# A change to a kernel

A Trainium2 kernel in Tile for eight cores. Each change is traced through the code before it is run; then its result is given, and at the end why.

## The inputs

From the reference program:

~~~python
D_MODEL = 1024
BATCH = 1
SEQ = 2048
DEPTH = 1
D_MIX = D_MODEL
ATTN_HEAD_DIM = 64
ATTN_HEADS = (D_MIX // 2) // ATTN_HEAD_DIM
ATTN_WIDTH = ATTN_HEADS * ATTN_HEAD_DIM
DILATED_PATTERNS = ((128, 1), (512, 4), (2048, 16))
ALIBI_MAX_BIAS = 8.0
HGRN_KEY_DIM = 128
HGRN_VAL_DIM = 128
HGRN_HEADS = (D_MIX - ATTN_WIDTH) // HGRN_VAL_DIM
HGRN_WIDTH = HGRN_HEADS * HGRN_VAL_DIM
HGRN_FDIM = HGRN_HEADS * HGRN_KEY_DIM
HGRN_CHUNK = 64
IN_SPLITS = (ATTN_WIDTH, ATTN_WIDTH, ATTN_WIDTH, HGRN_FDIM, HGRN_FDIM, HGRN_FDIM, HGRN_WIDTH, HGRN_WIDTH)
D_IN = 3 * ATTN_WIDTH + 3 * HGRN_FDIM + 2 * HGRN_WIDTH
N_EXPERTS = 16
CAPACITY_FACTOR = 2
D_FF_EXPERT = D_MODEL
NORM_EPS = 1e-6
NEG_INF = -1e30
kernel_name = "hybrid_dilated_attn_hgrn2_ecmoe"
_drawn_inputs = setup_float32
def setup_float32(seed: int = 0) -> dict:
    key = jax.random.key(0)
    ks = jax.random.split(key, 16)
    f32 = jnp.float32
    nrm = lambda k, shape, fan_in: jax.random.normal(k, shape, f32) * (fan_in ** -0.5)
    gain = lambda k, shape: 1.0 + 0.02 * jax.random.normal(k, shape, f32)
    return {
        "x": jax.random.normal(ks[0], (BATCH, SEQ, D_MODEL), f32),
        "norm1_w": gain(ks[1], (DEPTH, D_MODEL)),
        "w_in": nrm(ks[2], (DEPTH, D_MODEL, D_IN), D_MODEL),
        "attn_q_norm_w": gain(ks[3], (DEPTH, ATTN_HEAD_DIM)),
        "attn_k_norm_w": gain(ks[4], (DEPTH, ATTN_HEAD_DIM)),
        "hgrn_lb_fwd": 1.0 + 0.1 * jax.random.normal(ks[5], (DEPTH + 1, HGRN_FDIM), f32),
        "hgrn_lb_bwd": 1.0 + 0.1 * jax.random.normal(ks[6], (DEPTH + 1, HGRN_FDIM), f32),
        "hgrn_out_norm_w": gain(ks[7], (DEPTH, HGRN_VAL_DIM)),
        "w_out": nrm(ks[8], (DEPTH, D_MIX, D_MODEL), D_MIX),
        "norm2_w": gain(ks[9], (DEPTH, D_MODEL)),
        "w_router": nrm(ks[10], (DEPTH, D_MODEL, N_EXPERTS), D_MODEL),
        "w_expert_gate": nrm(ks[11], (DEPTH, N_EXPERTS, D_MODEL, D_FF_EXPERT), D_MODEL),
        "w_expert_up": nrm(ks[12], (DEPTH, N_EXPERTS, D_MODEL, D_FF_EXPERT), D_MODEL),
        "w_expert_down": nrm(ks[13], (DEPTH, N_EXPERTS, D_FF_EXPERT, D_MODEL), D_FF_EXPERT),
    }
def setup_float32(seed=0):
    import zlib
    import numpy as np
    out = dict(_drawn_inputs(seed))
    spreads = {}
    factors = {'norm1_w': 3.321,
     'attn_q_norm_w': 8.0,
     'attn_k_norm_w': 8.0,
     'hgrn_lb_fwd': 8.0,
     'hgrn_lb_bwd': 8.0,
     'hgrn_out_norm_w': 4.904,
     'norm2_w': 3.984}
    for name, (base, spread) in spreads.items():
        noise = np.random.default_rng([zlib.crc32(name.encode()), seed]).standard_normal(out[name].shape)
        drawn = base * np.exp(spread * noise) if base else spread * noise
        out[name] = jnp.asarray(drawn.astype(out[name].dtype))
    for name, factor in factors.items():
        out[name] = (out[name] * factor).astype(out[name].dtype)
    return out
def setup_inputs():
    return {k: jnp.asarray(v).astype(jnp.bfloat16) for k, v in setup_float32(0).items()}
~~~

## The kernel

This version passes the check below. Parts that the changes do not touch are left out, as marked.

~~~python
import numpy as np
import concourse.bass as bass
import concourse.tile as tile
from concourse import mybir
from concourse.kernels.custom_comms import mesh
F32 = mybir.dt.float32
BF = mybir.dt.bfloat16
HF = mybir.dt.float16
I32 = mybir.dt.int32
U32 = mybir.dt.uint32
AF = mybir.ActivationFunctionType
OP = mybir.AluOpType
# ... lines 13 to 16 left out
S = 2048
NB = 16
KC = 8
# ... lines 20 to 28 left out
def kernel(tc, ins, outs):
    nc = tc.nc
    pid = nc.partition_id()
    par = pid % 2
# ... lines 33 to 35 left out
    with es:
        const = es.enter_context(tc.sbuf_pool(name="const", bufs=1))
        longp = es.enter_context(tc.sbuf_pool(name="longp", bufs=1))
        mid = es.enter_context(contextlib.ExitStack())
        mp = mid.enter_context(tc.sbuf_pool(name="mp", bufs=1))
        pr_ = es.enter_context(contextlib.ExitStack())
        wts = pr_.enter_context(tc.sbuf_pool(name="wts", bufs=1, side="right"))
        psA = es.enter_context(tc.psum_pool(name="psA", bufs=4))
        psS = es.enter_context(tc.psum_pool(name="psS", bufs=2))
        psC = es.enter_context(tc.psum_pool(name="psC", bufs=2))
        def pA(name="pa"):
            return psA.tile([128, 512], F32, name=name, tag="a")
        def pS(name="pss"):
            return psS.tile([128, 512], F32, name=name, tag="s")
        def pC(name="pcc"):
            return psC.tile([128, 512], F32, name=name, tag="c")
        onesb = const.tile([128, 128], BF, name="onesb")
        onesh = const.tile([128, 128], HF, name="onesh")
# ... lines 54 to 56 left out
        nc.gpsimd.affine_select(out=ijh[:, 0, :], in_=onesh[:], pattern=[[-1, 128]], compare_op=OP.is_equal,
                                fill=0.0, base=0, channel_multiplier=1)
        nc.gpsimd.affine_select(out=ijh[:, 1, :], in_=onesh[:], pattern=[[1, 128]], compare_op=OP.is_equal,
                                fill=0.0, base=-127, channel_multiplier=1)
        identh = ijh[:, 0, :]
# ... lines 62 to 65 left out
        epst = const.tile([128, 1], F32, name="epst")
# ... lines 67 to 78 left out
        def load_w(name, off, n, eng):
            t = wts.tile([128, KC, n], BF, name="wr_" + name)
            src = w_in[0].rearrange("(k p) c -> p k c", p=128)
# ... lines 82 to 101 left out
        with nc.allow_non_contiguous_dma(reason="small"):
            nc.gpsimd.dma_start(out=lbr[:, 0, :], in_=ins["hgrn_lb_fwd"][:, bass.ds(head * 128, 128)].rearrange("l p -> p l"))
            nc.gpsimd.dma_start(out=lbr[:, 1, :], in_=ins["hgrn_lb_bwd"][:, bass.ds(head * 128, 128)].rearrange("l p -> p l"))
        n1f = const.tile([128, KC], F32, name="n1f")
        nc.vector.tensor_copy(n1f[:], n1[:])
        act = mp
        hg = mp
        kT = act.tile([128, S], HF, name="kT")
        qT = act.tile([128, S], HF, name="qT")
        vT = act.tile([128, S], HF, name="vT")
        qh = hg.tile([128, S], HF, name="qh")
        qp = hg.tile([128, S], HF, name="qp")
        kh = hg.tile([128, S], HF, name="kh")
# ... lines 115 to 121 stand in the diff
        xo = woutp.tile([128, 2, 1024], BF, name="xo")
        hT = wts.tile([128, KC, S], HF, name="hT")
        rden = act.tile([128, S], BF, name="rden")
        num = act.tile([128, S], F32, name="num")
        qkr, msr = rden[:].bitcast(HF), num
        ss = const.tile([128, NB], F32, name="ss")
        rr = const.tile([128, NB], F32, name="rr")
        hpool = pr_.enter_context(tc.sbuf_pool(name="hpool", bufs=3, side="right"))
        tmp = pr_.enter_context(tc.sbuf_pool(name="tmp", bufs=2, side="right"))
        sqj = longp.tile([128, 1024], BF, name="sqj")
        wex = {}
        def load_expert(pool, e, nm):
            t = pool.tile([128, KC, 1024], BF, name=f"we_{nm}{e}")
            nc.sync.dma_start(out=t[:], in_=ins["w_expert_" + nm][0, e].rearrange("(k p) c -> p k c", p=128))
            wex[nm, e] = t
        wqkh = wts.tile([128, KC, 128], HF, name="wqkh")
        wvh = wts.tile([128, KC, 128], HF, name="wvh")
# ... lines 139 to 141 left out
        def scale_w(dst, src):
            n = src.shape[2]
            nc.vector.tensor_tensor(dst, src, n1[:].rearrange("p (k o) -> p k o", o=1).to_broadcast([128, KC, n]), OP.mult)
        def normalise(xt_, sscol, rcol, dst):
            nc.scalar.activation(sqj[:], xt_[:], AF.Square, accum_out=sscol)
            nc.vector.tensor_scalar(rcol, sscol, 1.0 / 1024, EPS, OP.mult, OP.add)
            nc.gpsimd.tensor_tensor(rcol, rcol, mhalf[:], OP.pow)
            nc.vector.tensor_scalar(dst, xt_[:], rcol, None, OP.mult)
        def transpose_block(h, dst, perm, eng):
            pt = psA.tile([128, KC, 128], HF, name="ptr", tag="a")
            for kc in range(KC):
                nc.tensor.transpose(pt[:, kc, :], h[:, kc * 128:(kc + 1) * 128], perm)
            if eng == 0:
                nc.scalar.activation(dst, pt[:], AF.Copy)
            else:
                nc.vector.tensor_copy(dst, pt[:])
# ... lines 158 to 174 left out
        def gate_consts():
            nc.vector.tensor_copy(lbt[:], lbr[:, bass.ds(par, 1), :].rearrange("p a b -> p (a b)"))
            nc.vector.tensor_tensor(lbd[:], lbt[:, 1:2], lbt[:, 0:1], OP.subtract)
            nc.scalar.activation(oml[:], lbd[:], AF.Tanh, scale=0.5)
            nc.vector.tensor_scalar(oml[:], oml[:], 0.5, 0.5, OP.mult, OP.add)
            nc.vector.tensor_scalar(omlh[:, 0:1], oml[:], -0.5, None, OP.mult)
            nc.vector.tensor_scalar(omlh[:, 1:2], oml[:], 0.5, None, OP.mult)
            nc.vector.tensor_scalar(fb[:], oml[:], -0.5, 1.0, OP.mult, OP.add)
            nc.vector.memset(bones[:], 0.0)
            nc.vector.memset(bones[0:64, 0:64], 1.0 / 64)
            nc.vector.memset(bones[64:128, 64:128], 1.0 / 64)
        bpool = mp
        slt = const.tile([128, 8], F32, name="slt")
        slope = const.tile([128, 1], F32, name="slope")
        dist = bpool.tile([128, 256], F32, name="dist")
        dneg = bpool.tile([128, 256], F32, name="dneg")
# ... lines 191 to 196 stand in the diff
                nc.sync.dma_start(out=wqk[64:128, 0:1], in_=ins["attn_k_norm_w"][0].rearrange("(p o) -> p o", o=1))
# ... lines 198 to 203 stand in the diff
                    nc.gpsimd.memset(v_[:, u * 512:(u + 1) * 512], 0.0)
            for t_ in (kT, vT):
                v_ = t_[64:65, :].bitcast(F32)
# ... lines 207 to 212 stand in the diff
            for l in range(7):
                B = 1 << l
                nb = 64 // B
                m = mask[:, 128 + 64 * l: 192 + 64 * l].rearrange("p (b t) -> p b t", t=B)
                nc.gpsimd.affine_select(out=m, in_=m, pattern=[[-2 * B, nb], [0, B]], compare_op=OP.is_ge,
                                        fill=0.0, base=0, channel_multiplier=1)
# ... lines 219 to 224 stand in the diff
            nc.gpsimd.iota(dist[:], pattern=[[1, 256]], base=-64, channel_multiplier=-1, allow_small_or_imprecise_dtypes=True)
            nc.vector.tensor_scalar(dneg[:], dist[:], -1.0, None, OP.mult)
            nc.vector.tensor_tensor(dneg[:], dneg[:], dist[:], OP.min)
            nc.gpsimd.affine_select(out=dneg[:], in_=dneg[:], pattern=[[1, 256]], compare_op=OP.is_ge,
                                    fill=-1e30, base=0, channel_multiplier=-1)
            nc.gpsimd.affine_select(out=dneg[:], in_=dneg[:], pattern=[[-1, 256]], compare_op=OP.is_ge,
                                    fill=-1e30, base=128, channel_multiplier=1)
            for d in (1, 4, 16):
                b = bpool.tile([128, 256], BF, name=f"bias{d}")
                nc.vector.tensor_scalar(b[:], dneg[:], slope[:], float(d), OP.mult, OP.mult)
                bias[d] = b
            nc.vector.tensor_scalar(wqkf[0:64], wqk[0:64, 0:1], 0.125, None, OP.mult)
            nc.vector.tensor_copy(wqkf[64:128], wqk[64:128, 0:1])
        sso = longp.tile([128, 2], F32, name="sso")
# ... lines 239 to 244 stand in the diff
                gate_consts()
            if j == 2:
                scale_w(wfh, wraw["f"][:])
            if j == 3:
                scale_w(whq, wraw["hq"][:])
                scale_w(whi, wraw["hi"][:])
        for c in range(4):
            cs = slice(c * 512, (c + 1) * 512)
            nxt = list(range(4 * c + 4, min(NB, 4 * c + 8)))
            p = proj(wfh, c)
            th = tmp.tile([128, 512], F32, name="th", tag="th")
            nc.scalar.activation(th[:], p[:], AF.Tanh, scale=0.5)
            if nxt:
                block(nxt[0])
            nc.vector.tensor_scalar(kh[:, cs], th[:], omlh[:, 0:1], omlh[:, 1:2], OP.mult, OP.add)
            nc.vector.tensor_scalar(fl[0][:, cs], th[:], omlh[:, 1:2], fb[:], OP.mult, OP.add)
            p = proj(whq, c)
            nc.scalar.activation(qh[:, cs], p[:], AF.Silu)
            if nxt:
                block(nxt[1])
            if c == 0:
                scale_w(wqkh[:, :, 0:64], wraw["q"][:])
                scale_w(wqkh[:, :, 64:128], wraw["k"][:])
                scale_w(wvh[:, :, 0:64], wraw["v"][:])
                scale_w(wvh[:, :, 64:128], wraw["v"][:])
            nc.vector.tensor_tensor(qp[:, cs], qh[:, cs], fl[0][:, cs], OP.mult)
            pv = pA("pv")
            for jj in range(4):
                j = 4 * c + jj
                for kc in range(KC):
                    nc.tensor.matmul(pv[:, jj * 128:(jj + 1) * 128], hT[:, kc, j * 128:(j + 1) * 128], whi[:, kc, :],
                                     start=(kc == 0), stop=(kc == KC - 1))
            nc.scalar.activation(vh[:, 4 * c:4 * c + 4, :].rearrange("p a b -> p (a b)"), pv[:], AF.Copy)
# ... lines 278 to 290 stand in the diff
            nc.vector.tensor_copy(qkr[:, cs], p[:])
# ... lines 292 to 329 stand in the diff
        _dbg(tc, "kh0", kh[:])
        _dbg(tc, "f7", fl[7][:])
        pr_.close()
# ... lines 333 to 433 stand in the diff
                    pt = psS.tile([128, 8, 128], HF, name="pvt", tag="s")
                    for i in range(8):
                        ti = g * 8 + i
                        r, n = ti // npr, ti % npr
                        nc.tensor.transpose(pt[:, i, :], vv[:, r, n * 128:(n + 1) * 128], identh)
                    nc.scalar.activation(vd[d][:, g * 8:(g + 1) * 8, :], pt[:, :, 0:66], AF.Copy)
                    yield
            tiles = {}
            for d in (1, 4, 16):
                L = S // d
                npr = L // 128
                tl = []
                for r in range(d):
                    for n in range(npr):
                        lo, hi = max(0, 128 * n - 64), min(L, 128 * n + 192)
                        tl.append((r, n, lo, hi, lo - (128 * n - 64)))
                tiles[d] = tl
            mx = {}
            for d in (16, 4, 1):
# ... lines 453 to 457 left out
                while i < NB:
# ... lines 459 to 461 left out
                    while len(grp) < per and i + len(grp) < NB:
# ... lines 463 to 467 left out
                        grp.append(o)
# ... lines 469 to 472 left out
                    bb = bias[d][:, c0:c0 + w].rearrange("p (o b) -> p o b", o=1).to_broadcast([128, n, w])
                    nc.tensor.matmul(pv, identb[:], bb, start=True, stop=False, skip_group_check=True)
                    for gi, ti in enumerate(grp):
                        r, nn, lo, hi, _ = tl[ti]
                        nc.tensor.matmul(pv[:, gi, :], sub(qT, d, r, nn * 128, nn * 128 + 128), sub(kT, d, r, lo, hi),
                                         start=False, stop=True, skip_group_check=True)
                    if n == 1:
                        o = mx[d][:, grp[0]:grp[0] + 1]
                    else:
                        st = grp[1] - grp[0]
                        o = mx[d][:, grp[0]:grp[-1] + 1:st]
# ... lines 484 to 501 stand in the diff
            e4 = mpool.tile([128, 4], BF, name="e4")
            e4f = mpool.tile([128, 4], F32, name="e4f")
            nc.vector.tensor_reduce(e4f[:], identb[:].rearrange("p (b r) -> p r b", r=4), AX.X, OP.add)
            nc.vector.tensor_copy(e4[:], e4f[:])
            r1 = mpool.tile([128, 16, 16], BF, name="r1")
            nc.vector.tensor_tensor(r1[:], mx[1][:].rearrange("p (j o) -> p j o", o=1).to_broadcast([128, 16, 16]),
                                    e1[:].rearrange("p (o r) -> p o r", o=1).to_broadcast([128, 16, 16]), OP.mult)
            r4 = mpool.tile([128, 4, 4, 4], BF, name="r4")
            m4v = mx[4][:].rearrange("p (r n) -> p n r", n=4)
            for n in range(4):
                nc.vector.tensor_tensor(r4[:, n], m4v[:, n:n + 1, :].to_broadcast([128, 4, 4]),
                                        e4[:].rearrange("p (a o) -> p a o", o=1).to_broadcast([128, 4, 4]), OP.mult)
            pj = pS("pj")
            for j in range(16):
                nc.tensor.matmul(pj[:, 0:16], bs1[:, 128 - 8 * j:256 - 8 * j], r1[:, j, :], start=(j == 0), stop=(j == 15))
            pj4 = pC("pj4")
            for n in range(4):
                nc.tensor.matmul(pj4[:, 0:16], bs4[:, 128 - 32 * n:256 - 32 * n], r4[:, n].rearrange("p a b -> p (a b)"),
# ... lines 520 to 528 stand in the diff
                for i in range(4):
                    nc.tensor.matmul(pr[:, i * 128:(i + 1) * 128], mz[:, g * 4 + i, :], identb[:], start=True, stop=True)
                nc.scalar.activation(qT[64:65, :].rearrange("p (i r) -> p r i", r=16)[:, g * 4:(g + 1) * 4, :],
                                     pr[64:65, :].rearrange("p (r i) -> p r i", r=4), AF.Copy, scale=-1.0)
            _dbg(tc, "qT2", qT[:])
            yield
            first = True
            for d in (16, 4, 1):
                tl = tiles[d]
                npr = NB // d
                acc = {}
                started = {}
                def flush(ci, d=d):
                    nonlocal first
                    p = acc.pop(ci)
                    if d == 16:
                        dst = num[0:65, :].rearrange("p (l r) -> p r l", r=16)[:, 4 * ci:4 * ci + 4, :]
                        src = p[0:65, :].rearrange("p (r l) -> p r l", r=4)
                    elif d == 4:
                        dst = num[0:65, :].rearrange("p (l r) -> p r l", r=4)[:, ci, :]
                        src = p[0:65, :]
                    else:
                        dst = num[0:65, ci * 512:(ci + 1) * 512]
                        src = p[0:65, :]
                    if d == 16:
# ... lines 554 to 559 stand in the diff
                    grp = list(range(i, i + per))
                    i += per
                    ps = pS("psB_")
                    offs = []
                    off = 0
                    for ti in grp:
                        offs.append(off)
                        off += tl[ti][3] - tl[ti][2]
                    first_mm = True
                    for gi, ti in enumerate(grp):
                        r, nn, lo, hi, c0 = tl[ti]
                        w = hi - lo
                        nc.tensor.matmul(ps[:, offs[gi]:offs[gi] + w], identb[:], bias[d][:, c0:c0 + w], start=first_mm, stop=False,
                                         skip_group_check=True)
                        first_mm = False
                    for gi, ti in enumerate(grp):
                        r, nn, lo, hi, c0 = tl[ti]
                        w = hi - lo
                        nc.tensor.matmul(ps[:, offs[gi]:offs[gi] + w], sub(kT, d, r, nn * 128, nn * 128 + 128), sub(qT, d, r, lo, hi),
# ... lines 579 to 581 left out
                    for gi, ti in enumerate(grp):
# ... lines 583 to 585 left out
                        while a < hi:
                            g0 = r * L + a
                            ci = g0 // 512
# ... lines 589 to 595 left out
                            nc.tensor.matmul(acc[ci][0:65, cc0:cc0 + b - a], vd[d][:, ti, 0:65],
                                             pt[:, offs[gi] + a - lo:offs[gi] + b - lo], start=st, stop=True, skip_group_check=True)
                            a = b
                        for ci in sorted(acc):
                            end = (ci + 1) * 512
                            if d == 1:
                                last = min(NB - 1, 4 * ci + 4)
                            else:
                                last = 4 * ci + 3
                            if ti >= last:
                                flush(ci)
                    yield
        def merge(a, b, na, nb):
            pend = [a, b]
            while pend:
                for g_, n_ in ((a, na), (b, nb)):
# ... lines 612 to 644 stand in the diff
        mxp = mxs.enter_context(tc.sbuf_pool(name="mxp", bufs=1, reuse_waits="tile"))
        mixT = mxp.tile([128, 8, 256], HF, name="mixT")
        gA = ghA[:].rearrange("p (h two) t -> p h two t", two=2)
        oS = mxp.tile([128, 4, 256], F32, name="oS")
        nc.vector.tensor_tensor(oS[:], gA[:, :, 0, :], gA[:, :, 1, ::-1], OP.add)
        sqo = mxp.tile([128, 4, 256], BF, name="sqo")
        nc.scalar.activation(sqo[:], oS[:], AF.Square)
        ones128 = tl_.tile([128, 128], BF, name="ones128")
        nc.gpsimd.memset(ones128[:], 1.0 / 128)
        wonf = tl_.tile([128, 1], F32, name="wonf")
        nc.vector.tensor_copy(wonf[:], won[:])
        ro = mxp.tile([128, 4, 256], F32, name="ro")
        for u in range(2):
            p = pA("pmo")
            nc.tensor.matmul(p[:], ones128[:], sqo[:, 2 * u:2 * u + 2, :].rearrange("p a b -> p (a b)"), start=True, stop=True)
            rv = ro[:, 2 * u:2 * u + 2, :].rearrange("p a b -> p (a b)")
            nc.scalar.activation(rv, p[:], AF.Ln, bias=epst[:])
            nc.scalar.activation(rv, rv, AF.Exp, scale=-0.5)
        nc.vector.scalar_tensor_tensor(oS[:], oS[:], wonf[:], ro[:], OP.mult, OP.mult)
# ... lines 664 to 687 left out
        pl = pA("pl")
# ... lines 689 to 749 left out
        nc.gpsimd.affine_select(out=ut[:], in_=onesb[:], pattern=[[1, 128]], compare_op=OP.is_gt, fill=0.0, base=0,
                                channel_multiplier=-1)
        zer = tl_.tile([128, 16], F32, name="zer")
        nc.vector.memset(zer[:], 0.0)
        def prefix(src, nm):
# ... lines 755 to 762 left out
            pos = tl_.tile([128, 2, 16], F32, name="pos" + nm)
# ... lines 764 to 766 left out
        posb, _ = prefix(sel[:, 1].rearrange("p e j -> p (e j)"), "b")
        _, inca = prefix(sel[:, 0].rearrange("p e j -> p (e j)"), "a")
# ... lines 769 to 775 left out
        pos, _ = prefix(keep[:].rearrange("p e j -> p (e j)"), "k")
# ... lines 777 to 789 left out
        ohp = es.enter_context(tc.sbuf_pool(name="ohp", bufs=4, reuse_waits="tile"))
        idx = tl_.tile([128, 2, 2], U32, name="idx")
        idxs = tl_.tile([128, 2, 2], U32, name="idxs")
        gate = tl_.tile([128, 2, 2], F32, name="gate")
# ... lines 794 to 811 left out
        gp = es.enter_context(tc.sbuf_pool(name="gp", bufs=2, reuse_waits="tile"))
# ... lines 813 to 834 left out
        def down(e, dh):
# ... lines 836 to 839 left out
                    nc.tensor.matmul(p[:], hid[e][:, f, hf * 128:(hf + 1) * 128], wex["down", e][:, f, dh * 512:(dh + 1) * 512],
                                     start=(f == 0), stop=(f == 7))
# ... lines 842 to 871 left out
        xpl = es.enter_context(tc.sbuf_pool(name="xpl", bufs=3, side="right", reuse_waits="tile"))
# ... lines 873 to 879 left out
~~~

## The check

Each version is built for the chip and then run in the instruction-level simulator with its race detector on. The run must end, and the outputs must be finite and agree with the reference within bounds. A version can fail by a data race, a semaphore race, a deadlock, NaN or inf, wrong values, a read of memory that it has not written, or a refusal by the build. The simulator fills memory that was never written with NaN and refuses most reads of bytes that still belong to an earlier tile. Tile gives a tile its slot at its first write; tiles of one tag take their slots in the order in which the code first writes them, while other ready work may be reordered; a deadlock over slots is found when the kernel is built.

## Change 1, to the kernel above

~~~diff
--- before.py
+++ after.py
@@ -115,7 +115,6 @@
         fl = [hg.tile([128, S >> l], F32, name=f"f{l}") for l in range(8)]
         vh = hg.tile([128, NB, 128], HF, name="vh")
         woutp = longp
-        wout = woutp.tile([128, 8, 1024], BF, name="wout")
         wgt = wts.tile([128, KC, 512], BF, name="wgt")
         wrt = woutp.tile([128, KC, 16], BF, name="wrt")
         n2b = woutp.tile([128, 1024], BF, name="n2b")
@@ -191,6 +190,9 @@
         bias = {}
         mask = bpool.tile([128, 576], HF, name="mask")
         wqkf = const.tile([128, 1], F32, name="wqkf")
+        def after_x(*aps):
+            for ap in aps:
+                nc.gpsimd.tensor_copy(ap, rr[0:1, NB - 1:NB])
         def consts_a():
             with nc.allow_non_contiguous_dma(reason="small"):
                 nc.sync.dma_start(out=wqk[0:64, 0:1], in_=ins["attn_q_norm_w"][0].rearrange("(p o) -> p o", o=1))
@@ -198,6 +200,9 @@
                 nc.sync.dma_start(out=won[:], in_=ins["hgrn_out_norm_w"][0].rearrange("(p o) -> p o", o=1))
             nc.gpsimd.affine_select(out=identb[:], in_=onesb[:], pattern=[[-1, 128]], compare_op=OP.is_equal,
                                     fill=0.0, base=0, channel_multiplier=1)
+            for t_ in (kT, qT, vT):
+                v_ = t_[64:65, :].bitcast(F32)
+                after_x(v_[:, 0:1], v_[:, 512:513])
             for t_ in (kT, qT, vT):
                 v_ = t_[64:128, :].bitcast(F32)
                 for u in range(2):
@@ -207,6 +212,7 @@
                 for u in range(2):
                     nc.gpsimd.memset(v_[:, u * 512:(u + 1) * 512], ONE_PAIR)
         def consts_b():
+            after_x(mask[0:1, 0:1])
             nc.gpsimd.memset(mask[:], 1.0)
             nc.gpsimd.affine_select(out=mask[:, 0:128], in_=mask[:, 0:128], pattern=[[-1, 128]], compare_op=OP.is_equal,
                                     fill=0.0, base=0, channel_multiplier=1)
@@ -219,6 +225,7 @@
                 nc.gpsimd.affine_select(out=m, in_=m, pattern=[[2 * B, nb], [0, B]], compare_op=OP.is_ge,
                                         fill=0.0, base=B - 1, channel_multiplier=-1)
         def consts_c():
+            after_x(slt[0:1, 0:1], dist[0:1, 0:1])
             for i in range(8):
                 nc.gpsimd.memset(slt[:, i:i + 1], 2.0 ** (-(i + 1)))
             nc.vector.tensor_copy(slope[:], slt[:, bass.ds(pid, 1)])
@@ -239,6 +246,132 @@
         rro = longp.tile([128, 2], F32, name="rro")
         hTo = wts.tile([128, KC, 256], HF, name="hTo")
         wgh = wgt[:].bitcast(HF)
+        at5 = [hg.tile([128, 8, 64], HF, name=f"at5{h}") for h in range(2)]
+        at6 = [hg.tile([128, 8, 64], HF, name=f"at6{h}") for h in range(2)]
+        bs1 = mp.tile([128, 256], BF, name="bs1")
+        bs4 = mp.tile([128, 256], BF, name="bs4")
+        mz = mp.tile([128, 16, 128], BF, name="mz")
+        def consts_d():
+            for t_ in at5 + at6:
+                v_ = t_[:].rearrange("p a b -> p (a b)").bitcast(F32)
+                after_x(v_[0:1, 0:1])
+                nc.gpsimd.memset(v_, 0.0)
+            for u in range(2):
+                v_ = mz[:].rearrange("p a b -> p (a b)").bitcast(F32)[:, u * 512:(u + 1) * 512]
+                after_x(v_[0:1, 0:1])
+                nc.gpsimd.memset(v_, 0.0)
+            after_x(bs1[0:1, 0:1], bs4[0:1, 0:1])
+            nc.gpsimd.memset(bs1[:], 1.0)
+            nc.gpsimd.affine_select(out=bs1[:], in_=bs1[:], pattern=[[-16, 256]], compare_op=OP.is_ge, fill=0.0,
+                                    base=16 * 128, channel_multiplier=1)
+            nc.gpsimd.affine_select(out=bs1[:], in_=bs1[:], pattern=[[16, 256]], compare_op=OP.is_ge, fill=0.0,
+                                    base=15 - 16 * 128, channel_multiplier=-1)
+            nc.gpsimd.memset(bs4[:], 1.0)
+            nc.gpsimd.affine_select(out=bs4[:], in_=bs4[:], pattern=[[-4, 256]], compare_op=OP.is_ge, fill=0.0,
+                                    base=4 * 128, channel_multiplier=1)
+            nc.gpsimd.affine_select(out=bs4[:], in_=bs4[:], pattern=[[4, 256]], compare_op=OP.is_ge, fill=0.0,
+                                    base=3 - 4 * 128, channel_multiplier=-1)
+        sbA = longp.tile([128, 8, 256], BF, name="sbA")
+        spool = mid.enter_context(tc.sbuf_pool(name="spool", bufs=8))
+        atp = mid.enter_context(tc.sbuf_pool(name="atp", bufs=2))
+        vd = {}
+        mpool = mp
+        state = {}
+        def hgrn(h, pH):
+            if h == 0:
+                state["f"] = spool.tile([128, 128], F32, name="stf", tag="stf", bufs=3)
+                nc.vector.memset(state["f"][:], 0.0)
+                state["h"] = spool.tile([128, 128], BF, name="sth", tag="sth")
+                nc.vector.memset(state["h"][:], 0.0)
+            if True:
+                hs = slice(h * 1024, (h + 1) * 1024)
+                atd = atp.tile([128, 8, 128], HF, name="atd", tag="atd")
+                atl = []
+                for g in range(2):
+                    pd = pH("pd")
+                    for i in range(4):
+                        c = h * 8 + g * 4 + i
+                        ts_ = slice(c * 128, (c + 1) * 128)
+                        nc.tensor.matmul(pd[:, i * 128:(i + 1) * 128], kh[:, ts_], qh[:, ts_], start=True, stop=True)
+                    nc.vector.tensor_tensor(atd[:, g * 4:(g + 1) * 4, :], pd[:].rearrange("p (c t) -> p c t", t=128),
+                                            mask[:, 0:128].rearrange("p (o t) -> p o t", o=1).to_broadcast([128, 4, 128]), OP.mult)
+                    yield
+                for l in range(7):
+                    B = 1 << l
+                    pl = pH("plev")
+                    for i in range(8):
+                        ts_ = slice((h * 8 + i) * 128, (h * 8 + i + 1) * 128)
+                        qv = qp[:, ts_].rearrange("p (b two t) -> p b two t", two=2, t=B)[:, :, 1, :]
+                        nc.tensor.matmul(pl[:, i * 64:(i + 1) * 64].rearrange("p (b t) -> p b t", t=B), kh[:, ts_], qv,
+                                         start=True, stop=True)
+                    qv = qp[:, hs].rearrange("p (b two t) -> p b two t", two=2, t=B)[:, :, 1, :]
+                    kv = kh[:, hs].rearrange("p (b two t) -> p b two t", two=2, t=B)[:, :, 0, :]
+                    nblk = 1024 // (2 * B)
+                    w = 1024 >> l
+                    fv = fl[l][:, h * w:(h + 1) * w].rearrange("p (b two) -> p b two", two=2)
+                    nc.vector.tensor_tensor(qv, qv, fv[:, :, 0:1].to_broadcast([128, nblk, B]), OP.mult)
+                    nc.gpsimd.tensor_tensor(kv, kv, fv[:, :, 1:2].to_broadcast([128, nblk, B]), OP.mult)
+                    plv = pl[:].rearrange("p (c t) -> p c t", t=64)
+                    if l < 5:
+                        at = atp.tile([128, 8, 64], HF, name="at", tag=f"at{l}")
+                        nc.vector.tensor_tensor(at[:], plv, mask[:, 128 + 64 * l:192 + 64 * l].rearrange("p (o t) -> p o t", o=1)
+                                                .to_broadcast([128, 8, 64]), OP.mult)
+                    elif l == 5:
+                        at = at5[h]
+                        nc.scalar.activation(at[0:32, :, 0:32], plv[0:32, :, 0:32], AF.Copy)
+                        nc.scalar.activation(at[64:96, :, 32:64], plv[64:96, :, 32:64], AF.Copy)
+                    else:
+                        at = at6[h]
+                        nc.scalar.activation(at[0:64], plv[0:64], AF.Copy)
+                    atl.append(at)
+                    yield
+                pkt = pH("pkt")[:].bitcast(HF).rearrange("p (c t) -> p c t", t=128)
+                for i in range(8):
+                    nc.tensor.transpose(pkt[:, i, :], kh[:, (h * 8 + i) * 128:(h * 8 + i + 1) * 128], identh)
+                ktk = atp.tile([128, 8, 128], HF, name="ktk", tag="ktk", bufs=1)
+                nc.scalar.activation(ktk[:], pkt, AF.Copy)
+                yield
+                for g in range(2):
+                    pu = pH("pu")
+                    for i in range(4):
+                        c = h * 8 + g * 4 + i
+                        nc.tensor.matmul(pu[:, i * 128:(i + 1) * 128], ktk[:, g * 4 + i, :], vh[:, c, :], start=True, stop=True)
+                    yield
+                    po = pH("po")
+                    for i in range(4):
+                        c = h * 8 + g * 4 + i
+                        ts_ = slice(c * 128, (c + 1) * 128)
+                        oc = po[:, i * 128:(i + 1) * 128]
+                        nc.tensor.matmul(oc, vh[:, c, :], atd[:, g * 4 + i, :], start=(i == 0), stop=False, skip_group_check=True)
+                        for l in range(7):
+                            B = 1 << l
+                            o = oc.rearrange("p (b two t) -> p b two t", two=2, t=B)[:, :, 1, :]
+                            nc.tensor.matmul(o, vh[:, c, :], atl[l][:, g * 4 + i, :].rearrange("p (b t) -> p b t", t=B),
+                                             start=False, stop=False, skip_group_check=True)
+                        nc.tensor.matmul(oc, state["h"][:], qp[:, ts_], start=False, stop=True, skip_group_check=True)
+                        if c < NB - 1:
+                            prv = state["f"]
+                            stf = state["f"] = spool.tile([128, 128], F32, name="stf", tag="stf", bufs=3)
+                            nc.vector.scalar_tensor_tensor(stf[:], prv[:], fl[7][:, c:c + 1], pu[:, i * 128:(i + 1) * 128],
+                                                           OP.mult, OP.add)
+                            sth = state["h"] = spool.tile([128, 128], BF, name="sth", tag="sth")
+                            nc.scalar.activation(sth[:], stf[:], AF.Copy)
+                        yield
+                    for u in range(2):
+                        j = h * 4 + g * 2 + u
+                        pos = par * (7 - 2 * j) + j
+                        nc.scalar.activation(sbA[:, bass.ds(pos, 1), :].rearrange("p a b -> p (a b)"), po[:, u * 256:(u + 1) * 256], AF.Copy)
+                    yield
+        def take(g_, n_):
+            for _ in range(n_):
+                next(g_, None)
+        h0 = hgrn(0, pC)
+        sg = longp.tile([128, 4, 256], HF, name="sg")
+        def qk_norm(cs):
+            nc.scalar.activation(msr[:, cs], msr[:, cs], AF.Ln, bias=epst[:])
+            nc.scalar.activation(msr[:, cs], msr[:, cs], AF.Exp, scale=-0.5)
+            nc.vector.scalar_tensor_tensor(kT[0:64, cs], qkr[64:128, cs], wqkf[64:128], msr[64:128, cs], OP.mult, OP.mult)
+            nc.vector.scalar_tensor_tensor(qT[0:64, cs], qkr[0:64, cs], wqkf[0:64], msr[0:64, cs], OP.mult, OP.mult)
         for j in range(4):
             block(j)
             if j == 1:
@@ -278,13 +411,33 @@
             if nxt:
                 block(nxt[2])
             if c == 2:
-                for t_ in (xo[0:1, 0, 0:1], wgt[0:1, 0, 0:1], wout[0:1, 0, 0:1], wrt[0:1, 0, 0:1], n2b[0:1, 0:1]):
+                for t_ in (xo[0:1, 0, 0:1], wgt[0:1, 0, 0:1], wrt[0:1, 0, 0:1], n2b[0:1, 0:1]):
                     nc.gpsimd.tensor_copy(t_, xts[NB - 1][0:1, 0:1])
                 nc.sync.dma_start(out=xo[:], in_=x[0, bass.ds(pid * 256, 256), :].rearrange("(t p) d -> p t d", p=128))
                 nc.sync.dma_start(out=wgt[:], in_=w_in[0].rearrange("(k p) c -> p k c", p=128)[:, :, 3584:4096])
-                nc.sync.dma_start(out=wout[:], in_=ins["w_out"][0].rearrange("(k p) c -> p k c", p=128))
                 nc.sync.dma_start(out=wrt[:], in_=ins["w_router"][0].rearrange("(k p) c -> p k c", p=128))
                 nc.sync.dma_start(out=n2b[:], in_=ins["norm2_w"][0:1, :].to_broadcast([128, 1024]))
+            for l in range(7):
+                w = 512 >> l
+                src = fl[l][:, c * w:(c + 1) * w].rearrange("p (b two) -> p b two", two=2)
+                nc.vector.tensor_tensor(fl[l + 1][:, c * (w // 2):(c + 1) * (w // 2)], src[:, :, 0], src[:, :, 1], OP.mult)
+            if c == 3:
+                for t in range(2):
+                    h = hpool.tile([128, 1024], HF, name="h", tag="h")
+                    normalise(xo[:, t, :], sso[:, t:t + 1], rro[:, t:t + 1], h[:])
+                    transpose_block(h, hTo[:, :, t * 128:(t + 1) * 128], identh, 1)
+                scale_w(wgh, wgt[:])
+                take(h0, 6)
+                for g2 in range(2):
+                    p = pA("pg")
+                    for u in range(2):
+                        hh = g2 * 2 + u
+                        for kc in range(KC):
+                            nc.tensor.matmul(p[:, u * 256:(u + 1) * 256], wgh[:, kc, hh * 128:(hh + 1) * 128], hTo[:, kc, :],
+                                             start=(kc == 0), stop=(kc == KC - 1))
+                    nc.scalar.activation(sg[:, 2 * g2:2 * g2 + 2, :].rearrange("p a b -> p (a b)"), p[:], AF.Silu)
+                nc.scalar.preload_act_table_set("natural_log_exp_and_others")
+                qk_norm(slice(0, 1536))
             p = proj(wqkh, c)
             sq = tmp.tile([128, 512], BF, name="sq", tag="sq")
             nc.scalar.activation(sq[:], p[:], AF.Square)
@@ -292,38 +445,18 @@
             if nxt:
                 block(nxt[3])
             p = proj(wvh, c)
-            nc.scalar.activation(vT[0:64, cs], p[0:64, :], AF.Copy)
             pm = pS("pms")
             nc.tensor.matmul(pm[:], bones[:], sq[:], start=True, stop=True)
             nc.scalar.activation(msr[:, cs], pm[:], AF.Copy)
-            for l in range(7):
-                w = 512 >> l
-                src = fl[l][:, c * w:(c + 1) * w].rearrange("p (b two) -> p b two", two=2)
-                nc.vector.tensor_tensor(fl[l + 1][:, c * (w // 2):(c + 1) * (w // 2)], src[:, :, 0], src[:, :, 1], OP.mult)
-            if c == 0:
+            if c == 3:
+                qk_norm(cs)
+            nc.scalar.activation(vT[0:64, cs], p[0:64, :], AF.Copy)
+            if c == 2:
+                consts_b()
+                consts_d()
                 consts_a()
-            if c == 1:
-                consts_b()
-            if c == 3:
                 consts_c()
-                for t in range(2):
-                    h = hpool.tile([128, 1024], HF, name="h", tag="h")
-                    normalise(xo[:, t, :], sso[:, t:t + 1], rro[:, t:t + 1], h[:])
-                    transpose_block(h, hTo[:, :, t * 128:(t + 1) * 128], identh, 1)
-                scale_w(wgh, wgt[:])
-        sg = longp.tile([128, 4, 256], HF, name="sg")
-        for g2 in range(2):
-            p = pA("pg")
-            for u in range(2):
-                hh = g2 * 2 + u
-                for kc in range(KC):
-                    nc.tensor.matmul(p[:, u * 256:(u + 1) * 256], wgh[:, kc, hh * 128:(hh + 1) * 128], hTo[:, kc, :],
-                                     start=(kc == 0), stop=(kc == KC - 1))
-            nc.scalar.activation(sg[:, 2 * g2:2 * g2 + 2, :].rearrange("p a b -> p (a b)"), p[:], AF.Silu)
-        nc.scalar.activation(msr[:], msr[:], AF.Ln, bias=epst[:])
-        nc.scalar.activation(msr[:], msr[:], AF.Exp, scale=-0.5)
-        nc.vector.scalar_tensor_tensor(qT[0:64, :], qkr[0:64, :], wqkf[0:64], msr[0:64, :], OP.mult, OP.mult)
-        nc.vector.scalar_tensor_tensor(kT[0:64, :], qkr[64:128, :], wqkf[64:128], msr[64:128, :], OP.mult, OP.mult)
+                take(h0, 6)
         _dbg(tc, "qT", qT[:])
         _dbg(tc, "kT", kT[:])
         _dbg(tc, "vh", vh[:])
@@ -333,101 +466,20 @@
         wpool1 = es.enter_context(tc.sbuf_pool(name="wpool1", bufs=1, side="right", reuse_waits="tile"))
         w0s = es.enter_context(contextlib.ExitStack())
         wpool0 = w0s.enter_context(tc.sbuf_pool(name="wpool0", bufs=1, side="right", reuse_waits="tile"))
-        for pl_, e_, nm_ in ((wpool0, 0, "gate"), (wpool0, 0, "up"), (wpool0, 0, "down"), (wpool1, 1, "gate")):
-            load_expert(pl_, e_, nm_)
-        sbA = longp.tile([128, 8, 256], BF, name="sbA")
-        spool = mid.enter_context(tc.sbuf_pool(name="spool", bufs=8))
-        atp = mid.enter_context(tc.sbuf_pool(name="atp", bufs=2))
-        ptp = mid.enter_context(tc.sbuf_pool(name="ptp", bufs=3))
-        stf = hg.tile([128, 128], F32, name="stf")
-        vd = {}
-        mpool = mp
-        def hgrn():
-            nc.vector.memset(stf[:], 0.0)
-            sth = spool.tile([128, 128], BF, name="sth", tag="sth")
-            nc.vector.memset(sth[:], 0.0)
-            for h in range(2):
-                hs = slice(h * 1024, (h + 1) * 1024)
-                atd = atp.tile([128, 8, 128], HF, name="atd", tag="atd")
-                atl = []
-                for g in range(2):
-                    pd = pA("pd")
-                    for i in range(4):
-                        c = h * 8 + g * 4 + i
-                        ts_ = slice(c * 128, (c + 1) * 128)
-                        nc.tensor.matmul(pd[:, i * 128:(i + 1) * 128], kh[:, ts_], qh[:, ts_], start=True, stop=True)
-                    nc.vector.tensor_tensor(atd[:, g * 4:(g + 1) * 4, :], pd[:].rearrange("p (c t) -> p c t", t=128),
-                                            mask[:, 0:128].rearrange("p (o t) -> p o t", o=1).to_broadcast([128, 4, 128]), OP.mult)
-                    yield
-                for l in range(7):
-                    B = 1 << l
-                    pl = pA("plev")
-                    for i in range(8):
-                        ts_ = slice((h * 8 + i) * 128, (h * 8 + i + 1) * 128)
-                        qv = qp[:, ts_].rearrange("p (b two t) -> p b two t", two=2, t=B)[:, :, 1, :]
-                        nc.tensor.matmul(pl[:, i * 64:(i + 1) * 64].rearrange("p (b t) -> p b t", t=B), kh[:, ts_], qv,
-                                         start=True, stop=True)
-                    qv = qp[:, hs].rearrange("p (b two t) -> p b two t", two=2, t=B)[:, :, 1, :]
-                    kv = kh[:, hs].rearrange("p (b two t) -> p b two t", two=2, t=B)[:, :, 0, :]
-                    nblk = 1024 // (2 * B)
-                    w = 1024 >> l
-                    fv = fl[l][:, h * w:(h + 1) * w].rearrange("p (b two) -> p b two", two=2)
-                    nc.vector.tensor_tensor(qv, qv, fv[:, :, 0:1].to_broadcast([128, nblk, B]), OP.mult)
-                    nc.gpsimd.tensor_tensor(kv, kv, fv[:, :, 1:2].to_broadcast([128, nblk, B]), OP.mult)
-                    plv = pl[:].rearrange("p (c t) -> p c t", t=64)
-                    if l < 5:
-                        at = atp.tile([128, 8, 64], HF, name="at", tag=f"at{l}")
-                        nc.vector.tensor_tensor(at[:], plv, mask[:, 128 + 64 * l:192 + 64 * l].rearrange("p (o t) -> p o t", o=1)
-                                                .to_broadcast([128, 8, 64]), OP.mult)
-                    elif l == 5:
-                        at = at5[h]
-                        nc.scalar.activation(at[0:32, :, 0:32], plv[0:32, :, 0:32], AF.Copy)
-                        nc.scalar.activation(at[64:96, :, 32:64], plv[64:96, :, 32:64], AF.Copy)
-                    else:
-                        at = at6[h]
-                        nc.scalar.activation(at[0:64], plv[0:64], AF.Copy)
-                    atl.append(at)
-                    yield
-                pkt = psA.tile([128, 8, 128], HF, name="pkt", tag="a")
-                for i in range(8):
-                    nc.tensor.transpose(pkt[:, i, :], kh[:, (h * 8 + i) * 128:(h * 8 + i + 1) * 128], identh)
-                ktk = atp.tile([128, 8, 128], HF, name="ktk", tag="ktk", bufs=1)
-                nc.scalar.activation(ktk[:], pkt[:], AF.Copy)
-                yield
-                for g in range(2):
-                    pu = pA("pu")
-                    for i in range(4):
-                        c = h * 8 + g * 4 + i
-                        nc.tensor.matmul(pu[:, i * 128:(i + 1) * 128], ktk[:, g * 4 + i, :], vh[:, c, :], start=True, stop=True)
-                    yield
-                    po = pA("po")
-                    for i in range(4):
-                        c = h * 8 + g * 4 + i
-                        ts_ = slice(c * 128, (c + 1) * 128)
-                        oc = po[:, i * 128:(i + 1) * 128]
-                        nc.tensor.matmul(oc, vh[:, c, :], atd[:, g * 4 + i, :], start=(i == 0), stop=False, skip_group_check=True)
-                        for l in range(7):
-                            B = 1 << l
-                            o = oc.rearrange("p (b two t) -> p b two t", two=2, t=B)[:, :, 1, :]
-                            nc.tensor.matmul(o, vh[:, c, :], atl[l][:, g * 4 + i, :].rearrange("p (b t) -> p b t", t=B),
-                                             start=False, stop=False, skip_group_check=True)
-                        nc.tensor.matmul(oc, sth[:], qp[:, ts_], start=False, stop=True, skip_group_check=True)
-                        if c < NB - 1:
-                            nc.vector.scalar_tensor_tensor(stf[:], stf[:], fl[7][:, c:c + 1], pu[:, i * 128:(i + 1) * 128],
-                                                           OP.mult, OP.add)
-                            sth = spool.tile([128, 128], BF, name="sth", tag="sth")
-                            nc.scalar.activation(sth[:], stf[:], AF.Copy)
-                        yield
-                    for u in range(2):
-                        j = h * 4 + g * 2 + u
-                        pos = par * (7 - 2 * j) + j
-                        nc.scalar.activation(sbA[:, bass.ds(pos, 1), :].rearrange("p a b -> p (a b)"), po[:, u * 256:(u + 1) * 256], AF.Copy)
-                    yield
+        ptp = mid.enter_context(tc.sbuf_pool(name="ptp", bufs=3, reuse_waits="tile"))
+        wout = wpool1.tile([128, 8, 1024], BF, name="wout")
+        nc.sync.dma_start(out=wout[:], in_=ins["w_out"][0].rearrange("(k p) c -> p k c", p=128))
+        for nm_ in ("gate", "up", "down"):
+            load_expert(wpool0, 0, nm_)
+        sbB = longp.tile([64, 8, 256], BF, name="sbB")
+        rdh = rden[:].bitcast(HF)
+        for u in range(4):
+            nc.gpsimd.memset(rden[:].bitcast(F32)[:, u * 256:(u + 1) * 256], 0.0)
         def sub(t, d, r, a, b):
             return t[:].rearrange("p (l r) -> p r l", r=d)[:, r, a:b]
         def attn():
             for d in (1, 4, 16):
-                vd[d] = mp.tile([128, NB, 66], HF, name=f"v{d}")
+                vd[d] = ptp.tile([128, NB, 66], HF, name=f"v{d}", bufs=1)
                 vv = vT[:].rearrange("p (l r) -> p r l", r=d)
                 npr = NB // d
                 for g in range(2):
@@ -484,18 +536,6 @@
                     nc.vector.tensor_reduce(o, pv, AX.X, OP.max)
                     yield
             e1 = mpool.tile([128, 16], BF, name="e1")
-            bs1 = mpool.tile([128, 256], BF, name="bs1")
-            nc.gpsimd.memset(bs1[:], 1.0)
-            nc.gpsimd.affine_select(out=bs1[:], in_=bs1[:], pattern=[[-16, 256]], compare_op=OP.is_ge, fill=0.0,
-                                    base=16 * 128, channel_multiplier=1)
-            nc.gpsimd.affine_select(out=bs1[:], in_=bs1[:], pattern=[[16, 256]], compare_op=OP.is_ge, fill=0.0,
-                                    base=15 - 16 * 128, channel_multiplier=-1)
-            bs4 = mpool.tile([128, 256], BF, name="bs4")
-            nc.gpsimd.memset(bs4[:], 1.0)
-            nc.gpsimd.affine_select(out=bs4[:], in_=bs4[:], pattern=[[-4, 256]], compare_op=OP.is_ge, fill=0.0,
-                                    base=4 * 128, channel_multiplier=1)
-            nc.gpsimd.affine_select(out=bs4[:], in_=bs4[:], pattern=[[4, 256]], compare_op=OP.is_ge, fill=0.0,
-                                    base=3 - 4 * 128, channel_multiplier=-1)
             e1f = mpool.tile([128, 16], F32, name="e1f")
             nc.vector.tensor_reduce(e1f[:], identb[:].rearrange("p (b r) -> p r b", r=16), AX.X, OP.add)
             nc.vector.tensor_copy(e1[:], e1f[:])
@@ -520,9 +560,6 @@
                                  start=(n == 0), stop=(n == 3))
             mj = mpool.tile([128, 16], F32, name="mj")
             nc.vector.tensor_tensor(mj[:], pj[:, 0:16], mx[16][:], OP.max)
-            mz = mpool.tile([128, 16, 128], BF, name="mz")
-            for u in range(2):
-                nc.gpsimd.memset(mz[:].rearrange("p a b -> p (a b)").bitcast(F32)[:, u * 512:(u + 1) * 512], 0.0)
             nc.vector.tensor_tensor(mz[:, :, 64], pj4[:, 0:16], mj[:], OP.max)
             for g in range(4):
                 pr = pS("pr")
@@ -554,6 +591,17 @@
                         nc.scalar.activation(dst, src, AF.Copy)
                     else:
                         nc.vector.tensor_tensor(dst, dst, src, OP.add)
+                    if d == 1:
+                        cs = slice(ci * 512, (ci + 1) * 512)
+                        nc.scalar.activation(num[64:65, cs], num[64:65, cs], AF.Ln)
+                        nc.scalar.activation(rdh[64:65, cs], num[64:65, cs], AF.Exp, scale=-1.0)
+                        pr = pA("pden")
+                        nc.tensor.matmul(pr[:], onesh[:], rdh[:, cs], start=True, stop=True)
+                        for u in range(2):
+                            j = 2 * ci + u
+                            pos = par * (7 - 2 * j) + j
+                            nc.vector.tensor_tensor(sbB[:, bass.ds(pos, 1), :].rearrange("p a b -> p (a b)"),
+                                                    num[0:64, j * 256:(j + 1) * 256], pr[0:64, u * 256:(u + 1) * 256], OP.mult)
                 per = 4 if d == 16 else 2
                 i = 0
                 while i < NB:
@@ -612,33 +660,23 @@
                     for _ in range(n_):
                         if g_ in pend and next(g_, "end") == "end":
                             pend.remove(g_)
-        at5 = [hg.tile([128, 8, 64], HF, name=f"at5{h}") for h in range(2)]
-        at6 = [hg.tile([128, 8, 64], HF, name=f"at6{h}") for h in range(2)]
-        for t_ in at5 + at6:
-            nc.gpsimd.memset(t_[:].rearrange("p a b -> p (a b)").bitcast(F32), 0.0)
-        merge(hgrn(), attn(), 1, 1)
+        h1 = hgrn(1, pA)
+        at_ = attn()
+        def seq():
+            yield from h0
+            yield from h1
+        merge(seq(), at_, 1, 2)
         _dbg(tc, "qT2", qT[:])
         _dbg(tc, "sbA", sbA[:])
         ghA = longp.tile([128, 8, 256], BF, name="ghA")
         mesh.tile_mesh_alltoall_device(tc, ghA[:], sbA[:], replica_groups=ALL)
-        nc.scalar.activation(num[64:65, :], num[64:65, :], AF.Ln)
-        nc.gpsimd.memset(rden[:], 0.0)
-        nc.scalar.activation(rden[64:65, :], num[64:65, :], AF.Exp, scale=-1.0)
-        sbB = longp.tile([64, 8, 256], BF, name="sbB")
-        for c in range(4):
-            pr = pA("pden")
-            nc.tensor.matmul(pr[:], onesb[:], rden[:, c * 512:(c + 1) * 512], start=True, stop=True)
-            for u in range(2):
-                j = 2 * c + u
-                pos = par * (7 - 2 * j) + j
-                nc.vector.tensor_tensor(sbB[:, bass.ds(pos, 1), :].rearrange("p a b -> p (a b)"),
-                                        num[0:64, j * 256:(j + 1) * 256], pr[0:64, u * 256:(u + 1) * 256], OP.mult)
         _dbg(tc, "sbB", sbB[:])
         ghB = longp.tile([64, 8, 256], BF, name="ghB")
         mesh.tile_mesh_alltoall_device(tc, ghB[:], sbB[:], replica_groups=ALL)
         mid.close()
         tl_ = es.enter_context(tc.sbuf_pool(name="tl", bufs=1, reuse_waits="tile"))
         tmp = es.enter_context(tc.sbuf_pool(name="tmp2", bufs=2, reuse_waits="tile"))
+        load_expert(tl_, 1, "gate")
         load_expert(tl_, 1, "up")
         load_expert(tl_, 1, "down")
         mxs = es.enter_context(contextlib.ExitStack())
~~~

### Trace

1. Hunks in order, without judgement:
   - `wout` leaves `longp`.
   - `after_x` is added: a GpSimd copy of `rr[0:1, 15:16]`. It is called in `consts_a`, `consts_b`, `consts_c` and the new `consts_d`.
   - `at5`, `at6`, `bs1`, `bs4` and `mz` are allocated in `mp` ahead of the loop and filled by the new `consts_d`.
   - `sbA`, `spool` and `atp` move up. `hgrn(h, pH)` is per half, with `state` and rotating `stf` (bufs=3).
   - `take`, `h0` and `qk_norm` are added, and `sg` moves up.
   - Chunk loop: the `fl` products move earlier. The `xo`, gate and `qk_norm(0:1536)` work goes before `proj(wqkh, 3)`. All constants move to c == 2, and `take(h0, 6)` runs at c == 2 and c == 3.
   - After the loop: `ptp` reuses memory, `wout` goes to `wpool1`, and `rden` is zeroed early. `vd` goes to `ptp`.
   - `flush` does the denominator and `sbB` for d == 1.
   - The merge becomes `merge(seq(), at_, 1, 2)`. Expert 1 gate goes to `tl_`.

2. Does `after_x` read `rr` before it is written? At c == 2, `nxt` is 12..15. `block(nxt[3])` is block 15 and precedes the constants in that trip. The body of `block` is left out, but `normalise` takes `rcol`, and `xts[NB - 1]` is read at the same c == 2 in the old code, so 16 blocks exist by then. The copied value lands in element 0 (and 512) and the following memset covers it: `v_[:, 0:512]` and `v_[:, 512:1024]` on 1024 F32 columns. Operands are SBUF only, which suits GpSimd.

3. The copy to `t_[64:65]` reads partition 0 and writes partition 64. Is that legal? An operand carries its own start address and both starts are on quadrant boundaries. The Trainium skill's GPSIMD reference says each core serves its own 16 partitions, and does not state a refusal for differing starts. This is a residual doubt; no printed line makes it a failure.

4. Which readers need the late constants?
   - `mask` is read only in `hgrn`, whose first step follows `consts_b()` in the same c == 2 trip.
   - `wqkf` is written in `consts_c` at c == 2 and first read by `qk_norm` at c == 3. Its source `wqk` is loaded by `consts_a`, just before `consts_c`.
   - `identb`'s printed readers are in `consts_c`'s successors and `attn`.
   - `at5` is read at l == 5, in the c == 3 take. `mz`, `bs1` and `bs4` are read in `attn`.

   Each is written first.

5. First take at c == 2, six steps: two `pd` groups and levels 0 to 3. Half 0 needs `kh`, `qh` and `qp` columns 0..1023, written at c = 0 and 1. `fl[l]` columns 0..(1024 >> l) are likewise complete: chunk c writes `fl[l+1]` at c*(w//2), and with w = 512 >> 6 = 8 for l = 6, `fl[7]` gets 4 columns a chunk. The in-place scaling touches `hs` = 0..1023 only; chunk 3 writes 1536..2047. No overlap.

6. Second take at c == 3: levels 4, 5, 6, then `pkt`, `pu`, and `po` with i = 0. That is six, leaving the generator with `pu` and `po` in both slots of tag "c". `pkt` is `[128, 512]` F32 bitcast to 1024 HF, split into 8 x 128: 2048 bytes, one bank. Each transpose of 128 HF elements starts 4-byte aligned, so the narrow-write rule is met.

7. Can the two held "c" slots deadlock? Ten steps of `h0` remain: three more i, one evacuation, then 1 + 4 + 1. With ratio 1 to 2 they end by attention step 20, and `pj4 = pC(...)` comes after the six `vd` yields and the maxima. Should an unseen line ask for a "c" tile earlier, it waits for `pu`, whose last readers (`scalar_tensor_tensor`, i = 3) need only `state`, `pu` and `fl[7]`; `po` needs `vh`, `atd`, `atl`, `qp` and `state["h"]`, also no new "c" tile. No cycle is visible; the pools of `proj` and `acc` stand in lines left out.

8. State rotation: `stf_c` reads `prv` and writes a new slot out of three; the reuse three later waits for readers already issued. `sth` has eight slots. `h1` starts after `h0` through `yield from`, so `state` carries across, and the zero start occurs only for h == 0.

9. `qk_norm(0:1536)`: `msr` and `qkr` for chunks 0 to 2 are written in earlier trips. The chunk-3 call follows `tensor_copy(qkr[:, cs])` and `activation(msr[:, cs], pm)`. Inputs for `kT` all start at partition 64 and those for `qT` at 0, so the quadrant rule holds. `num` is reused as the accumulator only later, in `flush`.

10. `flush` at d == 1: each ci flushes once, at `ti` >= 4*ci + 4 (15 for ci = 3), after d = 16 and d = 4 are complete. `rdh[64:65, cs]` = exp(-ln den). The other rows of `rden` are zeroed by four memsets of 256 F32, 4 x 256 = 1024 F32 = 2048 BF. `onesh` x `rdh` are both HF and give 1/den on every row. The subtracted maximum keeps den near or above one, so HF does not overflow. The vector product has one PSUM input.

11. Can `pden` starve tag "a"? With `pu` and `po` of `h1` live, plus one open `acc` should that pool be used, `pden` is the fourth of four, since the flushed `acc` was read first. It closes.

12. Space, in bytes per partition while `wts` is live. Added: `sth` 8*256 = 2048, `stf` 3*512 = 1536, `atd` 4096, `at0..4` 10240, `ktk` 2048, total 19968. Removed: `wout` 16384, old `stf` 512, `vd` 3*2112 = 6336, total 23232. The peak falls. Later, `wpool1` exchanges a 16 KiB gate for `wout`, and the tail's extra 16 KiB in `tl_` equals `wout`'s absence from `longp`.

13. Names: `wex["gate", 1]` is still set, by `load_expert(tl_, ...)`. `wout` is loaded before its use after the exchange. `wpool1` is entered on `es`, so it outlives `mid.close()`. `preload_act_table_set` has no printed counterpart; nothing printed decides against it.

14. Weighing: no printed line leads to a fault. The riskiest new access is the c == 3 step reading `at5` and `mask` inside the chunk loop, closed by `consts_b()` and `consts_d()` at c == 2. Small doubts are the partition-shifting GpSimd copy and slot use in lines left out. The forecast is a pass.

Verdict before the run: it passes the check (chance of passing: 77 in 100).

### Result

The version passed the check.

## Why change 1 passed

A near version read memory that it had not written, or went out of bounds:

~~~text
concourse.bass_interp.WorkerFailure: Worker process crashed during simulation: 1 (exit code 1), 2 (exit code 1), 3 (exit code 1), 4 (exit code 1), 6 (exit code 1), 7 (exit code 1), 8 (exit code 1)
Worker 1 raised RuntimeError: Attempt to read data for sbuf tensor rr_195 (id: 53) accessed memory that's uninitialized
(The other workers' errors are in this exception's `raised`, and on stderr.)
~~~

From that version to this one:

~~~diff
--- before.py
+++ after.py
@@ -452,10 +452,8 @@
                 qk_norm(cs)
             nc.scalar.activation(vT[0:64, cs], p[0:64, :], AF.Copy)
-            if c == 0:
-                consts_a()
-            if c == 1:
+            if c == 2:
                 consts_b()
                 consts_d()
-            if c == 2:
+                consts_a()
                 consts_c()
                 take(h0, 6)
@@ -594,15 +592,15 @@
                     else:
                         nc.vector.tensor_tensor(dst, dst, src, OP.add)
-                if d == 1:
-                    cs = slice(ci * 512, (ci + 1) * 512)
-                    nc.scalar.activation(num[64:65, cs], num[64:65, cs], AF.Ln)
-                    nc.scalar.activation(rdh[64:65, cs], num[64:65, cs], AF.Exp, scale=-1.0)
-                    pr = pA("pden")
-                    nc.tensor.matmul(pr[:], onesh[:], rdh[:, cs], start=True, stop=True)
-                    for u in range(2):
-                        j = 2 * ci + u
-                        pos = par * (7 - 2 * j) + j
-                        nc.vector.tensor_tensor(sbB[:, bass.ds(pos, 1), :].rearrange("p a b -> p (a b)"),
-                                                num[0:64, j * 256:(j + 1) * 256], pr[0:64, u * 256:(u + 1) * 256], OP.mult)
+                    if d == 1:
+                        cs = slice(ci * 512, (ci + 1) * 512)
+                        nc.scalar.activation(num[64:65, cs], num[64:65, cs], AF.Ln)
+                        nc.scalar.activation(rdh[64:65, cs], num[64:65, cs], AF.Exp, scale=-1.0)
+                        pr = pA("pden")
+                        nc.tensor.matmul(pr[:], onesh[:], rdh[:, cs], start=True, stop=True)
+                        for u in range(2):
+                            j = 2 * ci + u
+                            pos = par * (7 - 2 * j) + j
+                            nc.vector.tensor_tensor(sbB[:, bass.ds(pos, 1), :].rearrange("p a b -> p (a b)"),
+                                                    num[0:64, j * 256:(j + 1) * 256], pr[0:64, u * 256:(u + 1) * 256], OP.mult)
                 per = 4 if d == 16 else 2
                 i = 0
~~~

The easiest place to break is the read of `rr[0:1, NB - 1:NB]` in `after_x`. That is column 15 of `rr`, and it is meaningful only once block 15 has written it. `after_x` runs inside all four constant helpers.

The loop emits blocks 0 to 3 before the chunks, 4 to 7 at c == 0, 8 to 11 at c == 1 and 12 to 15 at c == 2. In the passing version all four helpers stand under `if c == 2:`, after `block(nxt[3])`, which is block 15 there. Tile therefore sees a write before the read and orders the GpSimd copy behind it.

The near version called `consts_a()` at c == 0, with blocks 0 to 7 emitted, and `consts_b()` and `consts_d()` at c == 1, with blocks 0 to 11 emitted. No earlier write of column 15 existed in code order, so there was nothing to wait for. Its message names `rr` and uninitialized memory. The `consts_a()` copy, emitted first, is the likely first reader; the message names the tensor and not the instruction. The second hunk moves the `if d == 1:` block into `flush` and does not touch `rr`, so it has no part in this message.

The deciding rule comes from the checker: a GpSimd `tensor_copy` may not read memory never written. That the copied value is then covered by a memset does not excuse the read. The body of `block` is left out, but `normalise` takes `rcol`, and the pass agrees with column 15 being written by block 15.

On a chip. No chip run of this version is shown, and a pass in the simulator leaves that open.

The trace in hindsight. The forecast was right. Step 2 decided it: it placed `block(nxt[3])`, block 15, before the constants at c == 2.

One supporting reason in step 2 is false: "`xts[NB - 1]` is read at the same c == 2 in the old code, so 16 blocks exist by then". That read precedes `block(nxt[3])`; 15 blocks, 0 to 14, are emitted there, and it shows only that the x tile is available.

The result settles for the build and simulator the partition-shifting copy of step 3 and `preload_act_table_set` of step 13. It also shows no slot deadlock in steps 7 and 11, which rested on left-out lines for `proj` and `acc`. Step 10's "keeps den near or above one" rests on the printed maxima (`mj`, `mz`, row 64 of `qT`) and on the exponential, which stands in lines left out. Step 4 is wrong that `at5` is read at l == 5: level 5 writes parts of it, and the `po` matmuls read it first, later in the same take; `consts_d()` comes before both, so its conclusion holds.

To carry over. When a dummy read is added to delay constants until a late tile is written, check in code order that each call of the helper comes after the block that writes the exact column read, even if the copied value is overwritten at once.
